# A change to a kernel

A Trainium2 kernel in Tile for eight cores. Each change is traced through the code before it is run; then its result is given, and at the end why.

## The inputs

From the reference program:

~~~python
D_MODEL = 1024
BATCH = 1
SEQ = 256
DEPTH = 1
HEAD_DIM = 64
NSA_KV_GROUPS = 2
NSA_HEADS = (D_MODEL // 2) // HEAD_DIM
NSA_HPG = NSA_HEADS // NSA_KV_GROUPS
NSA_WIDTH = NSA_HEADS * HEAD_DIM
NSA_BRANCHES = 3
CMP_BLOCK = 32
CMP_STRIDE = 16
CMP_HIDDEN = 256
SEL_BLOCK = 64
SEL_TOPN = 16
WINDOW = 512
DIFF_QK_DIM = 64
DIFF_V_DIM = 2 * DIFF_QK_DIM
DIFF_HEADS = (D_MODEL - NSA_WIDTH) // DIFF_V_DIM
DIFF_WIDTH = DIFF_HEADS * DIFF_V_DIM
MIX_WIDTH = NSA_WIDTH + DIFF_WIDTH
N_ATTN_HEADS = NSA_HEADS + DIFF_HEADS
OFF_NSA_KV = NSA_WIDTH
OFF_NSA_GATE = OFF_NSA_KV + NSA_BRANCHES * 2 * NSA_KV_GROUPS * HEAD_DIM
OFF_DIFF_Q = OFF_NSA_GATE + NSA_HEADS * NSA_BRANCHES
OFF_DIFF_K = OFF_DIFF_Q + DIFF_HEADS * 2 * DIFF_QK_DIM
OFF_DIFF_V = OFF_DIFF_K + DIFF_HEADS * 2 * DIFF_QK_DIM
IN_COLS = OFF_DIFF_V + DIFF_WIDTH
REL_BUCKETS = 32
REL_MAX_DIST = 128
PEER_HEADS = 8
PEER_NKEYS = 128
PEER_EXPERTS = PEER_NKEYS ** 2
PEER_TOPK = 16
PEER_QDIM = 256
QBLOCK = 128
def setup_float32(seed: int = 0) -> dict:
    key = jax.random.key(0)
    ks = jax.random.split(key, 22)
    f32 = jnp.float32
    L, D = DEPTH, D_MODEL
    def nrm(k, shape, sd):
        return sd * jax.random.normal(k, shape, f32)
    return {
        'x': nrm(ks[0], (BATCH, SEQ, D), 1.0),
        'c': nrm(ks[1], (BATCH, D), 1.0),
        'rel_bias': nrm(ks[2], (REL_BUCKETS, N_ATTN_HEADS), 0.5),
        'ada_w': nrm(ks[3], (L, D, 6 * D), 0.5 * D ** -0.5),
        'ada_b': nrm(ks[4], (L, 6 * D), 0.02),
        'norm1_g': 1.0 + nrm(ks[5], (L, D), 0.02),
        'norm2_g': 1.0 + nrm(ks[6], (L, D), 0.02),
        'w_in': nrm(ks[7], (L, D, IN_COLS), D ** -0.5),
        'w_out': nrm(ks[8], (L, MIX_WIDTH, D), MIX_WIDTH ** -0.5),
        'cmp_pos': nrm(ks[9], (L, 2, CMP_BLOCK, HEAD_DIM), 0.02),
        'cmp_w1': nrm(ks[10], (L, 2, CMP_BLOCK * HEAD_DIM, CMP_HIDDEN), (CMP_BLOCK * HEAD_DIM) ** -0.5),
        'cmp_w2': nrm(ks[11], (L, 2, CMP_HIDDEN, HEAD_DIM), CMP_HIDDEN ** -0.5),
        'lam_q1': nrm(ks[12], (L, DIFF_QK_DIM), 0.1),
        'lam_k1': nrm(ks[13], (L, DIFF_QK_DIM), 0.1),
        'lam_q2': nrm(ks[14], (L, DIFF_QK_DIM), 0.1),
        'lam_k2': nrm(ks[15], (L, DIFF_QK_DIM), 0.1),
        'diff_subln_g': 1.0 + nrm(ks[16], (L, DIFF_V_DIM), 0.02),
        'peer_wq': nrm(ks[17], (L, D, PEER_HEADS * PEER_QDIM), D ** -0.5),
        'peer_sub_keys': nrm(ks[18], (L, 2, PEER_NKEYS, PEER_QDIM // 2), (PEER_QDIM // 2) ** -0.5),
        'peer_u': nrm(ks[19], (L, PEER_EXPERTS, D), D ** -0.5),
        'peer_v': nrm(ks[20], (L, PEER_EXPERTS, D), 1.0),
        'final_g': 1.0 + nrm(ks[21], (D,), 0.02),
    }
def setup_float32(seed=0):
    import zlib
    import numpy as np
    out = dict(_drawn_inputs(seed))
    spreads = {}
    factors = {'norm1_g': 4.566,
     'cmp_pos': 22.009,
     'lam_q1': 2.972,
     'lam_q2': 21.916,
     'diff_subln_g': 19.554,
     'final_g': 7.544,
     'norm2_g': 3.745}
    for name, (base, spread) in spreads.items():
        noise = np.random.default_rng([zlib.crc32(name.encode()), seed]).standard_normal(out[name].shape)
        drawn = base * np.exp(spread * noise) if base else spread * noise
        out[name] = __import__('jax').numpy.asarray(drawn.astype(out[name].dtype))
    for name, factor in factors.items():
        out[name] = (out[name] * factor).astype(out[name].dtype)
    return out
def setup_inputs():
    return {k: jnp.asarray(v).astype(jnp.bfloat16) for k, v in setup_float32(0).items()}
~~~

## The kernel

This version passes the check below. Parts that the changes do not touch are left out, as marked.

~~~python
import math
import ml_dtypes
import numpy as np
import concourse.bass as bass
from concourse import mybir
A = mybir.AluOpType
F = mybir.ActivationFunctionType
X = mybir.AxisListType.X
BF = mybir.dt.bfloat16
F32 = mybir.dt.float32
I32 = mybir.dt.int32
CORES = ("core_a", "core_b", "hbm")
NEG = -1e30
def input_shard_spec():
    return {
        "c": (None, CORES),
        "ada_w": (None, CORES, None),
        "peer_u": (None, CORES, None),
        "peer_v": (None, CORES, None),
    }
def _consts():
    c = np.zeros((128, 128 * 4 + 2 + 512), np.float32)
# ... lines 23 to 35 left out
def _codes():
    t = [(a << 4) | b for a in range(2) for b in range(16)]
    t += [(a << 4) | b for a in (2, 3) for b in range(5)]
    t += [(a << 4) | b for a in range(4, 16) for b in range(3)]
    row = np.concatenate([np.arange(128), np.arange(128), np.array(t)]).astype(np.int32)
    return np.broadcast_to(row, (128, row.size)).copy()
LAM_INIT = 0.8 - 0.6 * math.exp(-0.3 * 0)
def kernel(tc, ins, outs):
    with tc.manual_schedule():
        _body(tc, ins, outs[0])
def _body(tc, ins, out):
    nc = tc.nc
    V, S, G, T, SY = nc.vector, nc.scalar, nc.gpsimd, nc.tensor, nc.sync
    mm = T.matmul
    cst = nc.inline_tensor(_consts(), name="cst")
    cstu = nc.inline_tensor(_codes(), name="cstu")
    gate = nc.dram_tensor("gate", [16, 1], F32)
    gateb = nc.dram_tensor("gateb", [16, 1], BF)
    dd = nc.dram_tensor("dtoep", [12, 512], BF)
    with tc.sbuf_pool(name="sb", bufs=1) as sb, tc.psum_pool(name="pa", bufs=4) as pa, tc.psum_pool(
        name="pb", bufs=2
    ) as pb, tc.psum_pool(name="pt", bufs=2) as ptp, tc.sbuf_pool(name="unp", bufs=2) as unp:
        def st(shape, dt, name, tag=None):
            return sb.tile(shape, dt, name=name, tag=tag or name)
        def PA(shape=(128, 512), dt=F32):
            return pa.tile(list(shape), dt, name="pa")
        def PB(shape=(128, 512), dt=F32):
            return pb.tile(list(shape), dt, name="pb")
        def PT(shape=(128, 1024), dt=BF):
            return ptp.tile(list(shape), dt, name="pt")
        cs = st([128, 514 + 512], BF, "cs")
        ccol = st([128, 1], BF, "ccol")
        xn = st([128, 2, 1024], BF, "xn", "xn")
# ... lines 69 to 71 left out
        S.dma_start(out=cs[:, 0:514], in_=cst[:, 0:514])
        SY.dma_start(out=ccol[:], in_=ins["c"].rearrange("o p -> p o"))
        xv = ins["x"].rearrange("o (j p) d -> p (o j) d", p=128)
        SY.dma_start(out=xn[:, 0], in_=xv[:, 0])
        SY.dma_start(out=ada1[:], in_=ins["ada_w"][0, :, 0:2048])
        SY.dma_start(out=xn[:, 1], in_=xv[:, 1])
        S.preload_act_table_set("natural_log_exp_and_others")
        S.dma_start(out=relx[0:32, :], in_=ins["rel_bias"][:, :])
        S.dma_start(out=cs[:, 514:1026], in_=cst[:, 514:1026])
        pid = SY.partition_id()
        pidG = G.partition_id()
        pidS = S.partition_id()
        ident, anti, iota, ones, vld, Eoh = (
            cs[:, 0:128], cs[:, 128:256], cs[:, 256:384], cs[:, 384:512], cs[:, 512:513], cs[:, 514:1026],
        )
        vrow = st([73, 128], BF, "vrow")
        G.dma_start(out=vrow[0:48, :], in_=ins["ada_b"].rearrange("o (k p) -> (o k) p", p=128))
        G.dma_start(out=vrow[48:56, :], in_=ins["norm1_g"].rearrange("o (k p) -> (o k) p", p=128))
        G.dma_start(out=vrow[56:64, :], in_=ins["norm2_g"].rearrange("o (k p) -> (o k) p", p=128))
        G.dma_start(out=vrow[64:72, :], in_=ins["final_g"].rearrange("(k p) -> k p", p=128))
        G.dma_start(out=vrow[72:73, :], in_=ins["diff_subln_g"][:, :])
        W = ins["w_in"].rearrange("o (k p) n -> p (o k) n", p=128)
        wa = st([128, 8, 963], BF, "wa", "wa")
        g64 = (pid // 4) * 64
        d128 = (pid // 2) * 128
        par = pid % 2
        def load_w(dst, n, src):
            SY.dma_start(out=wa[:, :, dst : dst + n], in_=W[:, :, bass.ds(src, n)])
        w1 = st([128, 16, 64], BF, "w1")
        posr = st([16, 128], BF, "posr")
        ada2 = st([128, 4096], BF, "ada2")
        w2 = st([64, 2, 4, 64], BF, "w2")
        xo = st([32, 1024], BF, "xo")
        woN = st([128, 4, 1024], BF, "woN")
        woD = st([128, 4, 1024], BF, "woD")
        wq = st([128, 8, 256], BF, "wq")
        skr = st([128, 2, 128], BF, "skr")
        codes = st([128, 256 + 78], I32, "codes")
        vv = st([128, 16, 1024], BF, "vv")
        U = ins["peer_u"].rearrange("o (n p) d -> p (o n) d", p=128)
        Vd = ins["peer_v"].rearrange("o (n p) d -> p (o n) d", p=128)
        ngate = iter(range(16))
        def hold(ap):
            i = next(ngate)
            SY.dma_start(out=(gate if ap.dtype == F32 else gateb)[i : i + 1, :], in_=ap)
        mod1 = st([128, 8, 16], F32, "mod1")
        mod2 = st([128, 8, 32], F32, "mod2")
# ... lines 119 to 121 left out
        H = st([128, 8, 8, 32], BF, "H")
        RT = [st([128, 3, 16], BF, f"RT{j}") for j in range(2)]
        GR = [st([128, 8, 256], BF, f"GR{j}") for j in range(2)]
        rR = [st([128, 8, 128], BF, f"rR{j}") for j in range(2)]
        fin = [st([128, 8, 128], BF, f"fin{j}") for j in range(2)]
        allb = [mod1, mod2, hidA, rN, rD, H, *RT, *GR, *rR, *fin]
        with tc.collective(replica_groups=[list(range(8))], shared_outs=[b[:] for b in allb], sems=len(allb)) as cc:
            sem = iter(cc.sems)
            def xchg(dst, src, **kw):
                s = next(sem)
                n = cc.remote_dma_broadcast_einops(dst, src, remote_sem=s, **kw)
                cc.wait_inc(s, n, acquire=[dst])
# ... lines 134 to 147 left out
            junk = st([128, 128], BF, "junk")
            hT = st([128, 8, 256], BF, "hT")
            rstd1 = st([128, 2], F32, "rstd1")
            XP = [PA() for _ in range(4)]
            def rsqrt(dst, src, tmp, scale):
                S.activation(tmp, src, F.Ln, scale=scale, bias=epst[:, 0:1])
                S.activation(dst, tmp, F.Exp, scale=-0.5)
            def xp(k):
                return XP[k // 2][:, (k % 2) * 256 : (k % 2) * 256 + 256]
            def x_half(j):
                S.activation(hT[:, 4 * j : 4 * j + 4].rearrange("p a b -> p (a b)"), xn[:, j], F.Square, accum_out=ss[:, j : j + 1])
                rsqrt(rstd1[:, j : j + 1], ss[:, j : j + 1], ss[:, j : j + 1], 1.0 / 1024)
                dhi = st([128, 128], BF, f"dhi{j}")
                dlo = st([128, 128], BF, f"dlo{j}")
                V.tensor_scalar_mul(dhi[:], ident, rstd1[:, j : j + 1])
                V.scalar_tensor_tensor(out=dlo[:], in0=ident, scalar=rstd1[:, j : j + 1], in1=dhi[:], op0=A.mult, op1=A.subtract)
                return dhi, dlo
            def x_mm(j, d, ks=range(8)):
                for k in ks:
                    for i in range(2):
                        mm(xp(k)[:, j * 128 : (j + 1) * 128], lhsT=xn[:, j, k * 128 : (k + 1) * 128], rhs=d[i][:], start=(i == 0), stop=(i == 1))
            wt = ptp.tile([128, 512], F32, name="pt")
            def warm(n):
                for _ in range(n):
                    mm(wt[:], lhsT=ident, rhs=cs[:, 0:512], start=True, stop=True)
            d0 = x_half(0)
            x_mm(0, d0, range(4))
            pm = PB()
            for n in range(16):
                mm(pm[:, 2 * n : 2 * n + 2], lhsT=ada1[:, n * 128 : (n + 1) * 128], rhs=sil[:], start=True, stop=True)
            pd = PB()
            mm(pd[0:12, :], lhsT=relx[:], rhs=Eoh[0:33, :], start=True, stop=True)
            dsb = st([12, 512], BF, "dsb")
            S.copy(dsb[:], pd[0:12, :])
            m1s = st([128, 16], F32, "m1s")
            V.reduce_sum(m1s[:], pm[:, 0:32].rearrange("p (j h) -> p j h", h=2), axis=X)
            xchg(mod1[:], m1s[:], repeat="R p f -> S p R f")
            G.dma_start(out=dd[:, :], in_=dsb[:])
            bN = st([128, 256], BF, "bN")
            base = dd[bass.ds(pidG, 1), 0:16]
            G.dma_start(out=bN[:], in_=bass.AP(dd, base.offset, [[1, 128], [1, 256]]))
            bD = st([128, 256], BF, "bD")
            base = dd[bass.ds(pidG // 2 + 8, 1), bass.ds((1 - pidG % 2) * 16, 16)]
            G.dma_start(out=bD[:], in_=bass.AP(dd, base.offset, [[32, 8], [1, 16], [1, 256]]))
            lamq = st([128, 4, 64], BF, "lamq")
            for i, n in enumerate(("lam_q1", "lam_k1", "lam_q2", "lam_k2")):
# ... lines 194 to 208 left out
            hold(m1s[0:1, 0:1])
            SY.dma_start(out=posr[:], in_=ins["cmp_pos"].rearrange("o v (a b) d -> (o v) a (b d)", b=2)[bass.ds(par, 1)].rearrange("v a f -> (v a) f"))
            load_w(128, 64, 768 + g64)
            load_w(192, 64, 1024 + g64)
            SY.dma_start(
                out=w1[:],
                in_=ins["cmp_w1"].rearrange("o v (a p) h -> p (o v) a h", p=128)[:, bass.ds(par, 1), :, bass.ds((pid // 2) * 64, 64)].rearrange("p v a h -> p (v a) h"),
            )
            load_w(256, 64, pid * 64)
# ... lines 218 to 222 left out
            load_w(448, 128, 2328 + d128)
            SY.dma_start(out=w2[:, 0], in_=ins["cmp_w2"][0, 0].rearrange("(q p) n -> p q n", p=64))
            SY.dma_start(out=w2[:, 1], in_=ins["cmp_w2"][0, 1].rearrange("(q p) n -> p q n", p=64))
            shA = st([128, 8], F32, "shA")
            a1 = st([128, 8], F32, "a1")
# ... lines 228 to 231 left out
            V.tensor_add(shA[:], m1r[:, 0:8], bT[:, 0:8])
            hL = st([128, 8, 256], BF, "hL")
            xf = st([128, 8, 256], F32, "xf", "woD")
            for k in range(8):
                if k % 2 == 0:
                    V.tensor_scalar(out=hT[:, k], in0=xp(k), scalar1=a1[:, k : k + 1], scalar2=shA[:, k : k + 1], op0=A.mult, op1=A.add)
                else:
                    S.activation(hT[:, k], xp(k), F.Identity, scale=a1[:, k : k + 1], bias=shA[:, k : k + 1])
            def xf_(*ks):
                for k in ks:
                    S.activation(xf[:, k], xp(k), F.Identity, scale=a1[:, k : k + 1], bias=shA[:, k : k + 1])
                    if k % 2 == 0:
                        G.tensor_tensor(out=hL[:, k], in0=xf[:, k], in1=hT[:, k], op=A.subtract)
            xf_(0, 1)
            def proj(c0, n=128, lo=False, pool=PA):
                p = pool()
                for k in range(8):
                    mm(p[0:n, 0:256], lhsT=wa[:, k, c0 : c0 + n], rhs=hT[:, k], start=(k == 0), stop=(k == 7 and not lo))
                for k in (0, 2, 4, 6, 1, 3, 5, 7) if lo else ():
                    mm(p[0:n, 0:256], lhsT=wa[:, k, c0 : c0 + n], rhs=hL[:, k], start=False, stop=(k == 7))
                return p
            tok = st([128, 2, 256], BF, "tok")
            p = proj(0, pool=PB)
            S.copy(tok[0:64, 0, :], p[0:64, 0:256])
            V.tensor_copy(tok[64:128, 0, 0:255], p[0:64, 1:256])
            S.copy(tok[0:64, 1, :], p[64:128, 0:256])
            V.tensor_copy(tok[64:128, 1, 0:255], p[64:128, 1:256])
            xf_(2)
            p = proj(128, pool=PB)
            kT = st([128, 256], BF, "kT")
            S.copy(kT[:], p[:, 0:256])
            pp_ = PT()
            T.transpose(pp_[:, 0:16], posr[:], ident[0:16, 0:16])
            posT = st([128, 16], BF, "posT")
            V.tensor_copy(posT[:], pp_[:, 0:16])
            ph = PB()
            for a in range(16):
                mm(ph[0:64, 0:30], lhsT=w1[:, a], rhs=tok[:, :, 2 * a : 2 * a + 225 : 16], start=(a == 0), stop=(a == 15))
            for a in range(16):
                mm(ph[0:64, 32:33], lhsT=w1[:, a], rhs=posT[:, a : a + 1], start=(a == 0), stop=(a == 15))
            p = proj(256, 64, pool=PB)
            qT = st([128, 256], BF, "qT")
            pb_ = st([64, 1], F32, "pb_")
# ... lines 275 to 281 left out
            V.tensor_scalar_max(hu[:], hu[:], -50.0)
            S.activation(hu[:], hu[:], F.Exp, scale=-2.0 * math.sqrt(2.0 / math.pi))
            V.tensor_scalar_add(hu[:], hu[:], 1.0)
            V.reciprocal(hu[:], hu[:])
            hid = st([64, 30], BF, "hid")
            V.tensor_mul(hid[:], hu[:], hx[:])
            xchg(hidA[:], hid[:], repeat="R p f -> S p R f")
            S.mul(qT[0:64, :], p[0:64, 0:256], 0.125)
            V.tensor_scalar_mul(qT[64:128, :], p[0:64, 0:256], 0.125)
            xf_(3, 4, 5, 6, 7)
            for k in (1, 3, 5, 7):
                V.tensor_sub(hL[:, k], xf[:, k], hT[:, k])
            hold(hu[0:1, 0:1])
            SY.dma_start(out=ada2[:], in_=ins["ada_w"][0, :, 2048:6144])
            SY.dma_start(out=xo[:], in_=ins["x"][0, bass.ds(pid * 32, 32), :])
            SY.dma_start(out=woN[:], in_=ins["w_out"][0, 0:512].rearrange("(h p) n -> p h n", p=128))
            SY.dma_start(out=woD[:], in_=ins["w_out"][0, 512:1024].rearrange("(h p) n -> p h n", p=128))
            un0 = st([128, 2, 1024], BF, "un0", "xn")
            SY.dma_start(out=un0[:], in_=U[:, 0:2])
            un1 = unp.tile([128, 2, 1024], BF, name="un")
            SY.dma_start(out=un1[:], in_=U[:, 2:4])
            def maxes(segs, name):
                nm = st([128, len(segs)], F32, name + "m")
                for i, (ap, w) in enumerate(segs):
                    V.tensor_reduce(out=nm[:, i : i + 1], in_=ap, axis=X, op=A.max, negate=True)
                return nm
            def exps(segs, nm, name):
                sm = st([128, len(segs)], F32, name + "s")
                P = []
                for i, (ap, w) in enumerate(segs):
                    pt = st([128, w], BF, f"{name}p{i}")
                    S.activation(pt[:], ap, F.Exp, bias=nm[:, i : i + 1], accum_out=sm[:, i : i + 1])
                    P.append(pt)
                V.reciprocal(sm[:], sm[:])
                return P, sm
            def diag(scal, name):
                d = st([128, 128], BF, name)
                V.tensor_scalar_mul(d[:], ident, scal)
                return d
            def nsa_logits(j):
                w = 128 * (j + 1)
                L = [PA(), PA()]
                for b in range(2):
                    mm(L[b][:, 0:w], lhsT=anti, rhs=bN[:, 128 - 128 * j : 256], start=True, stop=False)
                    mm(L[b][:, 0:w], lhsT=qT[b * 64 : (b + 1) * 64, j * 128 : (j + 1) * 128], rhs=kT[b * 64 : (b + 1) * 64, 0:w], start=False, stop=True)
                return [(L[b][:, 0:w], w) for b in range(2)]
            pN = PB()
            def nsa_coef(j, sm):
                c = st([128, 2], F32, f"cf{j}")
                V.tensor_mul(c[:], sm[:], gt[:, j, 1:3])
                return [diag(c[:, i : i + 1], f"dn{j}{i}") for i in range(2)]
            def nsa_pt(j, P, dgn):
                pp = PA()
                for b in range(2):
                    for s in range(j + 1):
                        c = b * (j + 1) + s
                        mm(pp[:, c * 128 : (c + 1) * 128], lhsT=P[b][:, s * 128 : (s + 1) * 128], rhs=dgn[b][:], start=True, stop=True)
                pT_ = st([128, 256 * (j + 1)], BF, f"pT{j}")
                S.copy(pT_[:], pp[:, 0 : 256 * (j + 1)])
                return pT_
            def nsa_o(j, pT_):
                for b in range(2):
                    for s in range(j + 1):
                        c = b * (j + 1) + s
                        mm(pN[:, j * 128 : (j + 1) * 128], lhsT=vn[:, s, b * 128 : (b + 1) * 128], rhs=pT_[:, c * 128 : (c + 1) * 128], start=(c == 0), stop=False)
            s1 = nsa_logits(1)
            m1 = maxes(s1, "n1")
            s0 = nsa_logits(0)
            P1, sm1 = exps(s1, m1, "n1")
            m0 = maxes(s0, "n0")
            P0, sm0 = exps(s0, m0, "n0")
            p = proj(579, 128, True)
            dkT = st([128, 256], F32, "dkT")
            V.tensor_copy(dkT[:], p[:, 0:256])
            p = proj(707, 128, True)
            dqT = st([128, 8, 16], F32, "dqT")
            S.mul(
                dqT[:].unsqueeze(2),
                p[:, 0:256].rearrange("p (s q i) -> p s q i", s=8, q=2)[:, :, bass.ds(pidS % 2, 1), :],
                0.125,
            )
            lp = st([128, 2, 64], F32, "lp")
            V.tensor_mul(lp[:], lamq[:, 0::2, :], lamq[:, 1::2, :])
            ls = st([128, 2], F32, "ls")
            V.reduce_sum(ls[:], lp[:], axis=X)
            S.activation(ls[:], ls[:], F.Exp)
            nlam = st([128, 1], F32, "nlam")
            V.tensor_sub(nlam[:], ls[:, 1:2], ls[:, 0:1])
            V.tensor_scalar_add(nlam[:], nlam[:], -LAM_INIT)
            LD = [PA(), PA()]
            for m in range(2):
                mm(LD[m][:, 0:256], lhsT=anti, rhs=bD[:], start=True, stop=False)
                mm(LD[m][:, 0:256], lhsT=dqT[m * 64 : (m + 1) * 64].rearrange("p s i -> p (s i)"), rhs=dkT[m * 64 : (m + 1) * 64, :], start=False, stop=True)
            vn = st([128, 2, 384], BF, "vn")
            gt = st([128, 2, 3], F32, "gt")
            for j in range(2):
                p = PA()
                for k in range(8):
                    mm(p[:, 0:259], lhsT=hT[:, k, j * 128 : (j + 1) * 128], rhs=wa[:, k, 320:579], start=(k == 0), stop=(k == 7))
                V.tensor_scalar_max(gt[:, j], p[:, 256:259], -80.0)
                V.tensor_copy(
                    vn[:, j, 0:256].rearrange("p (b u d) -> p b u d", b=2, u=2),
                    p[:, 0:128].rearrange("p (b d) -> p b d", b=2).unsqueeze(2).to_broadcast([128, 2, 2, 64]),
                )
                S.copy(vn[:, j, 256:384], p[:, 128:256])
            S.activation(gt[:], gt[:], F.Exp, scale=-1.0)
            V.tensor_scalar_add(gt[:], gt[:], 1.0)
            V.reciprocal(gt[:], gt[:])
            V.tensor_mul(gt[:, 0, 0:1], gt[:, 0, 0:1], vld)
            dg1 = nsa_coef(1, sm1)
            dg0 = nsa_coef(0, sm0)
            sd = [(LD[m][:, 0:256], 256) for m in range(2)]
            md_ = maxes(sd, "dif")
            PD, smd = exps(sd, md_, "dif")
            V.tensor_mul(smd[:, 1:2], smd[:, 1:2], nlam[:])
            dg = [diag(smd[:, m : m + 1], f"dg{m}") for m in range(2)]
            pT1 = nsa_pt(1, P1, dg1)
            pT0 = nsa_pt(0, P0, dg0)
            pk = PB()
            for q in range(4):
                mm(pk[0:64, 0:30], lhsT=w2[:, 0, q], rhs=hidA[:, 2 * q, :], start=(q == 0), stop=(q == 3))
# ... lines 403 to 405 left out
            kc = st([64, 15], BF, "kc")
            S.copy(kc[:], pk[0:64, bass.ds((pidS // 4) * 15, 15)])
            vc = st([15, 128], BF, "vc")
            for u in range(2):
                S.copy(vc[:, u * 64 : (u + 1) * 64], pk[0:15, bass.ds((pidS // 4) * 64 + 64, 64)])
            pq = PA()
            for s in range(2):
                for m in range(2):
                    mm(pq[:, s * 128 : (s + 1) * 128], lhsT=PD[m][:, s * 128 : (s + 1) * 128], rhs=dg[m][:], start=(m == 0), stop=(m == 1))
            Lc = PA()
            for j in range(2):
                nb = 7 + 8 * j
                mm(Lc[:, j * 16 : j * 16 + nb], lhsT=anti, rhs=bN[:, 159 - 128 * j : 256 : 16], start=True, stop=False)
                mm(Lc[:, j * 16 : j * 16 + nb], lhsT=qT[0:64, j * 128 : (j + 1) * 128], rhs=kc[:, 0:nb], start=False, stop=True)
            pdT = st([128, 256], BF, "pdT")
            V.tensor_copy(pdT[:], pq[:, 0:256])
# ... lines 422 to 426 left out
            nsa_o(1, pT1)
            po = PA()
            for s in range(2):
                mm(po[:, 0:128], lhsT=pdT[:, s * 128 : (s + 1) * 128], rhs=vn[:, s, 256:384], start=(s == 0), stop=(s == 1))
# ... lines 431 to 434 left out
            V.tensor_copy(od[:], po[:, 0:128])
            pc_ = PB()
            for j in range(2):
                nb = 7 + 8 * j
                mm(pc_[0:nb, j * 128 : (j + 1) * 128], lhsT=Pc[j][:, 0:nb], rhs=dgc[j][:], start=True, stop=True)
            pTc = st([15, 256], BF, "pTc")
            V.tensor_copy(pTc[0:7, 0:128], pc_[0:7, 0:128])
            V.tensor_copy(pTc[:, 128:256], pc_[0:15, 128:256])
            mm(pN[:, 128:256], lhsT=vc[:, :], rhs=pTc[:, 128:256], start=False, stop=True)
            nsa_o(0, pT0)
            mm(pN[:, 0:128], lhsT=vc[0:7, :], rhs=pTc[0:7, 0:128], start=False, stop=True)
            sN = st([128, 8, 32], BF, "sN")
            S.copy(sN[:].rearrange("p s t -> p (s t)"), pN[:, 0:256])
            xchg(rN[:], sN[:], rearrange="R p S t -> S p R t")
            dgo = diag(so[:, 0:1], "dgo")
            pz = PA()
            mm(pz[:, 0:128], lhsT=od[:], rhs=dgo[:], start=True, stop=True)
            sD = st([128, 8, 16], BF, "sD")
            V.tensor_scalar_mul(sD[:], pz[:, 0:128].rearrange("p (s i) -> p s i", s=8), subg[:, 0:1])
            xchg(rD[:], sD[:], rearrange="R p S t -> S p R t")
            pm2 = PB()
            for n in range(32):
                mm(pm2[:, 2 * n : 2 * n + 2], lhsT=ada2[:, n * 128 : (n + 1) * 128], rhs=sil[:], start=True, stop=True)
            m2s = st([128, 32], F32, "m2s")
            V.reduce_sum(m2s[:], pm2[:, 0:64].rearrange("p (j h) -> p j h", h=2), axis=X)
# ... lines 460 to 465 left out
            def bk(ap, n=32):
                return ap.unsqueeze(2).to_broadcast([128, 8, n])
            def bt(ap, n=32):
                return ap.unsqueeze(1).to_broadcast([128, 8, n])
            uT = st([128, 16, 8, 128], BF, "uT")
            unw = st([128, 4, 2, 1024], BF, "unw", "wa")
            un = [un0[:], un1[:]] + [unw[:, i] for i in range(4)]
            hold(rD[0:1, 0, 0:1])
            SY.dma_start(out=wq[:], in_=ins["peer_wq"].rearrange("o (k p) n -> p (o k) n", p=128)[:, :, bass.ds(pid * 256, 256)])
            SY.dma_start(out=skr[:], in_=ins["peer_sub_keys"].rearrange("o v k d -> k (o v) d"))
            for i in range(2, 5):
                SY.dma_start(out=un[i], in_=U[:, 2 * i : 2 * i + 2])
            def u_transpose(e, eng=None):
                pu = PT()
                for k in range(8):
                    T.transpose(pu[:, k * 128 : (k + 1) * 128], un[e // 2][:, e % 2, k * 128 : (k + 1) * 128], ident)
                dst = uT[:, e].rearrange("p k t -> p (k t)")
                if eng is V:
                    V.tensor_copy(dst, pu[:])
                else:
                    S.copy(dst, pu[:])
            def u_pair(i, ev=None):
                u_transpose(2 * i, ev or V)
                u_transpose(2 * i + 1, S)
            iotaR = st([128, 128, 16], BF, "iotaR", "hT")
            V.tensor_copy(iotaR[:], iota.unsqueeze(2).to_broadcast([128, 128, 16]))
            u_pair(0)
            u_pair(1)
            rN2 = st([128, 4, 32], BF, "rN2")
            V.tensor_copy(rN2[0:64], rN[0:64, 0::2, :])
            S.copy(rN2[64:128], rN[64:128, 1::2, :])
            md = st([128, 32], F32, "md")
            V.reduce_sum(md[:], mod2[:].rearrange("p r f -> p f r"), axis=X)
            V.tensor_add(md[:], md[:], bT[:, 16:48])
            gA, shF, gF = md[:, 0:8], md[:, 8:16], md[:, 24:32]
            a2 = st([128, 8], F32, "a2")
            V.tensor_scalar_add(a2[:], md[:, 16:24], 1.0)
            V.tensor_mul(a2[:], a2[:], vt[:, 56:64])
            pw = PB()
            for c in range(8):
                d = pw[:, c * 32 : (c + 1) * 32]
                for h in range(4):
                    mm(d, lhsT=woN[:, h, c * 128 : (c + 1) * 128], rhs=rN2[:, h], start=(h == 0), stop=False)
                for h in range(4):
                    mm(d, lhsT=woD[:, h, c * 128 : (c + 1) * 128], rhs=rD[:, 2 * h : 2 * h + 2].rearrange("p a b -> p (a b)"), start=False, stop=(h == 3))
            u_pair(2)
            x1 = st([128, 8, 32], F32, "x1")
            V.tensor_mul(x1[:], pw[:, 0:256].rearrange("p (k t) -> p k t", k=8), bk(gA))
            V.tensor_add(x1[:], x1[:], xoT[:])
            def colnorm(xx, name, n):
                sq = st([128, 8, n], BF, name + "q")
                V.tensor_mul(sq[:], xx, xx)
                pn = PB()
                for k in range(8):
                    mm(pn[:, 0:n], lhsT=ones, rhs=sq[:, k], start=(k == 0), stop=(k == 7))
                r = st([128, n], F32, name + "r")
                rsqrt(r[:], pn[:, 0:n], r[:], 1.0 / 1024)
                return r
            r2 = colnorm(x1[:], "n2", 32)
            h2 = st([128, 8, 32], F32, "h2")
            V.tensor_mul(h2[:], x1[:], bk(a2[:]))
            V.tensor_mul(h2[:], h2[:], bt(r2[:]))
            hs = st([128, 8, 32], BF, "hs")
            V.tensor_add(hs[:], h2[:], bk(shF))
            xchg(H[:], hs[:], repeat="R p k t -> S p R k t")
            u_pair(3)
            u_pair(4)
            hold(H[0:1, 7, 7, 31:32])
            SY.dma_start(out=codes[:], in_=cstu[:, :])
            un6 = unp.tile([128, 2, 1024], BF, name="un")
            un7 = st([128, 2, 1024], BF, "un7", "xn")
            un += [un6[:], un7[:]]
            for i in range(5, 8):
                SY.dma_start(out=un[i], in_=U[:, 2 * i : 2 * i + 2])
            for i in range(1):
                SY.dma_start(out=vv[:, 2 * i : 2 * i + 2], in_=Vd[:, 2 * i : 2 * i + 2])
            psk = PT()
            skT = st([128, 2, 128], BF, "skT")
            for p_ in range(2):
                T.transpose(psk[:, p_ * 128 : (p_ + 1) * 128], skr[:, p_], ident)
            V.tensor_copy(skT[:].rearrange("p a b -> p (a b)"), psk[:, 0:256])
            qp = st([128, 2, 2, 8, 16], BF, "qp")
            for p_ in range(2):
                pq_ = PB()
                for k in range(8):
                    mm(pq_[:, 0:256], lhsT=wq[:, k, p_ * 128 : (p_ + 1) * 128], rhs=H[:, :, k, :], start=(k == 0), stop=(k == 7))
                V.tensor_copy(qp[:, p_].rearrange("p j r i -> p r j i"), pq_[:, 0:256].rearrange("p (r j i) -> p r j i", r=8, j=2))
            act = st([128, 16, 256], BF, "act", "ada2")
            def uphase(e2):
                p = PA()
                for i in range(2):
                    for k in range(8):
                        mm(p[:, i * 256 : (i + 1) * 256], lhsT=uT[:, 2 * e2 + i, k], rhs=H[:, :, k, :], start=(k == 0), stop=(k == 7))
                S.activation(act[:, 2 * e2 : 2 * e2 + 2].rearrange("p a t -> p (a t)"), p[:], F.Gelu_apprx_tanh)
            iota16 = iota[:, 0:16]
            psb = []
            for j in range(2):
                p = PB()
                for p_ in range(2):
                    mm(p[:, p_ * 128 : (p_ + 1) * 128], lhsT=qp[:, p_, j].rearrange("p r i -> p (r i)"), rhs=skT[:, p_], start=True, stop=True)
                psb.append(p)
            zs = []
            rts_ = []
            def topk(j):
                v16 = st([128, 2, 16], F32, f"v16{j}")
                w_ = st([128, 2, 128], F32, f"w_{j}", ("ada1", "w1")[j])
                w2_ = st([128, 2, 128], F32, f"w2_{j}", ("w2", "xo")[j])
                yield
                V.scalar_tensor_tensor(out=w_[:].rearrange("p a b -> p (a b)").bitcast(I32), in0=psb[j][:, 0:256].bitcast(I32), scalar=-128, in1=codes[:, 0:256], op0=A.bitwise_and, op1=A.bitwise_or)
                for p_ in range(2):
                    yield
# ... lines 577 to 584 left out
                for o, a0, na, nb in ((0, 0, 2, 16), (32, 2, 2, 5), (42, 4, 12, 3)):
                    yield
                    V.tensor_tensor(
                        out=cand[:, o : o + na * nb].rearrange("p (a b) -> p a b", b=nb),
                        in0=v16[:, 0, a0 : a0 + na].unsqueeze(2).to_broadcast([128, na, nb]),
                        in1=v16[:, 1, 0:nb].unsqueeze(1).to_broadcast([128, na, nb]),
                        op=A.add,
                    )
                yield
                V.scalar_tensor_tensor(out=cand[:].bitcast(I32), in0=cand[:].bitcast(I32), scalar=-256, in1=codes[:, 256:334], op0=A.bitwise_and, op1=A.bitwise_or)
                cw = st([128, 78], F32, f"cw{j}")
                best = st([128, 16], F32, f"best{j}")
# ... lines 597 to 618 left out
                rt = st([128, 3, 16], BF, f"rt{j}")
                zs.append(z)
                oh = st([128, 2, 16, 16], BF, f"oh{j}")
                yield
                V.tensor_tensor(out=oh[:], in0=abf[:, 0:2].unsqueeze(3).to_broadcast([128, 2, 16, 16]), in1=iota16.unsqueeze(1).unsqueeze(1).to_broadcast([128, 2, 16, 16]), op=A.is_equal)
                yield
                V.tensor_mul(oh[:], oh[:], abf[:, 2:4].unsqueeze(2).to_broadcast([128, 2, 16, 16]))
                yield
                with nc.allow_low_precision("small exact integers"):
# ... lines 628 to 631 left out
                V.tensor_scalar_mul(rt[:, 2], be[:], z[:, 0:1])
                rts_.append(rt)
            def run(*gens):
                live = list(gens)
                while live:
                    for g in list(live):
                        try:
                            next(g)
                        except StopIteration:
                            live.remove(g)
            def steps(g, n):
                for _ in range(n):
                    next(g)
            def send_rt(j, rt):
                prt = PT()
                for q in range(3):
                    T.transpose(prt[0:16, q * 128 : (q + 1) * 128], rt[:, q], ident)
                rts = st([16, 3, 8, 16], BF, f"rts{j}")
                S.copy(rts[:].rearrange("k q s i -> k (q s i)"), prt[0:16, 0:384])
                xchg(RT[j][:], rts[:], rearrange="R k q S i -> S (R k) q i")
            late = st([128, 2, 2, 2048], BF, "late", "wa")
            wv = late[:, 0].rearrange("p j (e r i) -> p j e r i", e=16, r=8)
            o1 = late[:, 1, 0].rearrange("p (c t) -> p c t", t=16)
            o2 = late[:, 1, 1].rearrange("p (c t) -> p c t", t=16)
            GS = [st([128, 8, 16, 16], BF, f"GS{j}", ("xn", "hL")[j]) for j in range(2)]
            def onehots(j):
                def b(q):
                    return RT[j][:, q, :].unsqueeze(1).to_broadcast([128, 128, 16])
                V.tensor_tensor(out=o2, in0=iotaR[:], in1=b(1), op=A.is_equal)
                V.tensor_tensor(out=o1, in0=iotaR[:], in1=b(0), op=A.is_equal)
                V.tensor_tensor(out=o1, in0=o1, in1=b(2), op=A.mult)
            def gates_mm(j):
                for i4 in range(4):
                    pg = PB()
                    for i in range(4):
                        t = i4 * 4 + i
                        mm(pg[:, i * 128 : (i + 1) * 128], lhsT=o2[:, :, t], rhs=o1[:, :, t], start=True, stop=True)
                    S.copy(GS[j][:].rearrange("p s e t -> p t (s e)")[:, i4 * 4 : i4 * 4 + 4, :], pg[:].rearrange("p (t c) -> p t c", t=4))
                xchg(GR[j][:], GS[j][:].rearrange("p s e t -> p s (e t)"), rearrange="R p S f -> S p R f")
            def load_v(lo, hi, ap):
                hold(ap)
                for i in range(lo, hi):
                    SY.dma_start(out=vv[:, 2 * i : 2 * i + 2], in_=Vd[:, 2 * i : 2 * i + 2])
            t0, t1 = topk(0), topk(1)
            steps(t0, 8)
            while not rts_:
                next(t0, None)
                next(t1, None)
            send_rt(0, rts_[0])
            run(t1)
            load_v(1, 3, zs[0][0:1, :])
            u_pair(5, S)
            send_rt(1, rts_[1])
            S.preload_act_table_set("gelu_apprx_tanh_and_others")
            for e2 in range(4):
                uphase(e2)
            u_pair(6, S)
            load_v(3, 8, zs[1][0:1, :])
            onehots(0)
            uphase(4)
            u_pair(7, S)
            uphase(5)
            gates_mm(0)
            onehots(1)
            uphase(6)
            uphase(7)
            gates_mm(1)
            acv = act[:].rearrange("p e (r j i) -> p e r j i", r=8, j=2)
            sR = [st([128, 8, 8, 16], BF, f"sR{j}", ("woN", "woD")[j]) for j in range(2)]
            def weigh(j):
                gr = GR[j][:].rearrange("p r (e i) -> p e r i", e=16)
                for e in range(0, 16, 4):
                    V.tensor_mul(wv[:, j, e : e + 4], acv[:, e : e + 4, :, j, :], gr[:, e : e + 4])
            def vphase(j):
                p = [PA(), PA()]
                for e in range(16):
                    for d in range(8):
                        mm(p[d // 4][:, (d % 4) * 128 : (d % 4 + 1) * 128], lhsT=vv[:, e, d * 128 : (d + 1) * 128], rhs=wv[:, j, e].rearrange("p r i -> p (r i)"), start=(e == 0 and d % 4 == 0), stop=(e == 15 and d % 4 == 3))
                for h in range(2):
                    (S.copy, V.tensor_copy)[h](
                        sR[j][:, :, h * 4 : h * 4 + 4, :].rearrange("p s d i -> p d s i"),
                        p[h][:].rearrange("p (d s i) -> p d s i", d=4, s=8),
                    )
                xchg(rR[j][:], sR[j][:].rearrange("p s d t -> p s (d t)"), rearrange="R p S f -> S p R f")
            def final(j):
                pf = PB()
                for r in range(8):
                    mm(pf[:, 0:128], lhsT=ident, rhs=rR[j][:, r], start=(r == 0), stop=(r == 7))
# ... lines 720 to 732 left out
                for h in range(2):
                    (SY, S)[h].dma_start(out=ov[j][:, 4 * h : 4 * h + 4], in_=fin[j][:, 4 * h : 4 * h + 4])
            weigh(0)
            S.preload_act_table_set("natural_log_exp_and_others")
            vphase(0)
            weigh(1)
# ... lines 739 to 742 left out
~~~

## The check

Each version is built for the chip and then run in the instruction-level simulator with its race detector on. The run must end, and the outputs must be finite and agree with the reference within bounds. A version can fail by a data race, a semaphore race, a deadlock, NaN or inf, wrong values, a read of memory that it has not written, or a refusal by the build. The simulator fills memory that was never written with NaN and refuses most reads of bytes that still belong to an earlier tile. Tile gives a tile its slot at its first write; tiles of one tag take their slots in the order in which the code first writes them, while other ready work may be reordered; a deadlock over slots is found when the kernel is built.

## Change 1, to the kernel above

~~~diff
--- before.py
+++ after.py
@@ -178,9 +178,9 @@
             pd = PB()
             mm(pd[0:12, :], lhsT=relx[:], rhs=Eoh[0:33, :], start=True, stop=True)
             dsb = st([12, 512], BF, "dsb")
-            S.copy(dsb[:], pd[0:12, :])
             m1s = st([128, 16], F32, "m1s")
             V.reduce_sum(m1s[:], pm[:, 0:32].rearrange("p (j h) -> p j h", h=2), axis=X)
+            V.tensor_copy(dsb[:], pd[0:12, :])
             xchg(mod1[:], m1s[:], repeat="R p f -> S p R f")
             G.dma_start(out=dd[:, :], in_=dsb[:])
             bN = st([128, 256], BF, "bN")
@@ -243,23 +243,24 @@
                     if k % 2 == 0:
                         G.tensor_tensor(out=hL[:, k], in0=xf[:, k], in1=hT[:, k], op=A.subtract)
             xf_(0, 1)
-            def proj(c0, n=128, lo=False, pool=PA):
+            def proj(c0, n=128, pool=PA, more=False):
                 p = pool()
                 for k in range(8):
-                    mm(p[0:n, 0:256], lhsT=wa[:, k, c0 : c0 + n], rhs=hT[:, k], start=(k == 0), stop=(k == 7 and not lo))
-                for k in (0, 2, 4, 6, 1, 3, 5, 7) if lo else ():
-                    mm(p[0:n, 0:256], lhsT=wa[:, k, c0 : c0 + n], rhs=hL[:, k], start=False, stop=(k == 7))
+                    mm(p[0:n, 0:256], lhsT=wa[:, k, c0 : c0 + n], rhs=hT[:, k], start=(k == 0), stop=(k == 7 and not more))
                 return p
+            def proj_lo(p, c0):
+                for k in (0, 2, 4, 6, 1, 3, 5, 7):
+                    mm(p[:, 0:256], lhsT=wa[:, k, c0 : c0 + 128], rhs=hL[:, k], start=False, stop=(k == 7))
             tok = st([128, 2, 256], BF, "tok")
             p = proj(0, pool=PB)
             S.copy(tok[0:64, 0, :], p[0:64, 0:256])
             V.tensor_copy(tok[64:128, 0, 0:255], p[0:64, 1:256])
             S.copy(tok[0:64, 1, :], p[64:128, 0:256])
             V.tensor_copy(tok[64:128, 1, 0:255], p[64:128, 1:256])
-            xf_(2)
             p = proj(128, pool=PB)
             kT = st([128, 256], BF, "kT")
             S.copy(kT[:], p[:, 0:256])
+            xf_(2, 3, 4, 5, 6, 7)
             pp_ = PT()
             T.transpose(pp_[:, 0:16], posr[:], ident[0:16, 0:16])
             posT = st([128, 16], BF, "posT")
@@ -288,18 +289,18 @@
             xchg(hidA[:], hid[:], repeat="R p f -> S p R f")
             S.mul(qT[0:64, :], p[0:64, 0:256], 0.125)
             V.tensor_scalar_mul(qT[64:128, :], p[0:64, 0:256], 0.125)
-            xf_(3, 4, 5, 6, 7)
             for k in (1, 3, 5, 7):
                 V.tensor_sub(hL[:, k], xf[:, k], hT[:, k])
+            pdk = proj(579, 128, PB, True)
+            pdq = proj(707, 128, PB, True)
             hold(hu[0:1, 0:1])
+            un0 = st([128, 2, 1024], BF, "un0", "xn")
+            SY.dma_start(out=un0[:], in_=U[:, 0:2])
             SY.dma_start(out=ada2[:], in_=ins["ada_w"][0, :, 2048:6144])
             SY.dma_start(out=xo[:], in_=ins["x"][0, bass.ds(pid * 32, 32), :])
             SY.dma_start(out=woN[:], in_=ins["w_out"][0, 0:512].rearrange("(h p) n -> p h n", p=128))
             SY.dma_start(out=woD[:], in_=ins["w_out"][0, 512:1024].rearrange("(h p) n -> p h n", p=128))
-            un0 = st([128, 2, 1024], BF, "un0", "xn")
-            SY.dma_start(out=un0[:], in_=U[:, 0:2])
             un1 = unp.tile([128, 2, 1024], BF, name="un")
-            SY.dma_start(out=un1[:], in_=U[:, 2:4])
             def maxes(segs, name):
                 nm = st([128, len(segs)], F32, name + "m")
                 for i, (ap, w) in enumerate(segs):
@@ -325,7 +326,6 @@
                     mm(L[b][:, 0:w], lhsT=anti, rhs=bN[:, 128 - 128 * j : 256], start=True, stop=False)
                     mm(L[b][:, 0:w], lhsT=qT[b * 64 : (b + 1) * 64, j * 128 : (j + 1) * 128], rhs=kT[b * 64 : (b + 1) * 64, 0:w], start=False, stop=True)
                 return [(L[b][:, 0:w], w) for b in range(2)]
-            pN = PB()
             def nsa_coef(j, sm):
                 c = st([128, 2], F32, f"cf{j}")
                 V.tensor_mul(c[:], sm[:], gt[:, j, 1:3])
@@ -350,14 +350,14 @@
             P1, sm1 = exps(s1, m1, "n1")
             m0 = maxes(s0, "n0")
             P0, sm0 = exps(s0, m0, "n0")
-            p = proj(579, 128, True)
+            proj_lo(pdk, 579)
             dkT = st([128, 256], F32, "dkT")
-            V.tensor_copy(dkT[:], p[:, 0:256])
-            p = proj(707, 128, True)
+            V.tensor_copy(dkT[:], pdk[:, 0:256])
+            proj_lo(pdq, 707)
             dqT = st([128, 8, 16], F32, "dqT")
             S.mul(
                 dqT[:].unsqueeze(2),
-                p[:, 0:256].rearrange("p (s q i) -> p s q i", s=8, q=2)[:, :, bass.ds(pidS % 2, 1), :],
+                pdq[:, 0:256].rearrange("p (s q i) -> p s q i", s=8, q=2)[:, :, bass.ds(pidS % 2, 1), :],
                 0.125,
             )
             lp = st([128, 2, 64], F32, "lp")
@@ -388,6 +388,7 @@
             V.tensor_scalar_add(gt[:], gt[:], 1.0)
             V.reciprocal(gt[:], gt[:])
             V.tensor_mul(gt[:, 0, 0:1], gt[:, 0, 0:1], vld)
+            pN = PB()
             dg1 = nsa_coef(1, sm1)
             dg0 = nsa_coef(0, sm0)
             sd = [(LD[m][:, 0:256], 256) for m in range(2)]
@@ -473,7 +474,8 @@
             hold(rD[0:1, 0, 0:1])
             SY.dma_start(out=wq[:], in_=ins["peer_wq"].rearrange("o (k p) n -> p (o k) n", p=128)[:, :, bass.ds(pid * 256, 256)])
             SY.dma_start(out=skr[:], in_=ins["peer_sub_keys"].rearrange("o v k d -> k (o v) d"))
-            for i in range(2, 5):
+            SY.dma_start(out=codes[:], in_=cstu[:, :])
+            for i in range(1, 4):
                 SY.dma_start(out=un[i], in_=U[:, 2 * i : 2 * i + 2])
             def u_transpose(e, eng=None):
                 pu = PT()
@@ -488,9 +490,8 @@
                 u_transpose(2 * i, ev or V)
                 u_transpose(2 * i + 1, S)
             iotaR = st([128, 128, 16], BF, "iotaR", "hT")
-            V.tensor_copy(iotaR[:], iota.unsqueeze(2).to_broadcast([128, 128, 16]))
+            G.tensor_copy(iotaR[:], iota.unsqueeze(2).to_broadcast([128, 128, 16]))
             u_pair(0)
-            u_pair(1)
             rN2 = st([128, 4, 32], BF, "rN2")
             V.tensor_copy(rN2[0:64], rN[0:64, 0::2, :])
             S.copy(rN2[64:128], rN[64:128, 1::2, :])
@@ -508,7 +509,6 @@
                     mm(d, lhsT=woN[:, h, c * 128 : (c + 1) * 128], rhs=rN2[:, h], start=(h == 0), stop=False)
                 for h in range(4):
                     mm(d, lhsT=woD[:, h, c * 128 : (c + 1) * 128], rhs=rD[:, 2 * h : 2 * h + 2].rearrange("p a b -> p (a b)"), start=False, stop=(h == 3))
-            u_pair(2)
             x1 = st([128, 8, 32], F32, "x1")
             V.tensor_mul(x1[:], pw[:, 0:256].rearrange("p (k t) -> p k t", k=8), bk(gA))
             V.tensor_add(x1[:], x1[:], xoT[:])
@@ -528,14 +528,13 @@
             hs = st([128, 8, 32], BF, "hs")
             V.tensor_add(hs[:], h2[:], bk(shF))
             xchg(H[:], hs[:], repeat="R p k t -> S p R k t")
-            u_pair(3)
-            u_pair(4)
+            u_pair(1)
+            u_pair(2)
             hold(H[0:1, 7, 7, 31:32])
-            SY.dma_start(out=codes[:], in_=cstu[:, :])
             un6 = unp.tile([128, 2, 1024], BF, name="un")
             un7 = st([128, 2, 1024], BF, "un7", "xn")
             un += [un6[:], un7[:]]
-            for i in range(5, 8):
+            for i in range(4, 8):
                 SY.dma_start(out=un[i], in_=U[:, 2 * i : 2 * i + 2])
             for i in range(1):
                 SY.dma_start(out=vv[:, 2 * i : 2 * i + 2], in_=Vd[:, 2 * i : 2 * i + 2])
@@ -653,7 +652,7 @@
             wv = late[:, 0].rearrange("p j (e r i) -> p j e r i", e=16, r=8)
             o1 = late[:, 1, 0].rearrange("p (c t) -> p c t", t=16)
             o2 = late[:, 1, 1].rearrange("p (c t) -> p c t", t=16)
-            GS = [st([128, 8, 16, 16], BF, f"GS{j}", ("xn", "hL")[j]) for j in range(2)]
+            GS = [st([128, 8, 16, 16], BF, f"GS{j}", ("woN", "hL")[j]) for j in range(2)]
             def onehots(j):
                 def b(q):
                     return RT[j][:, q, :].unsqueeze(1).to_broadcast([128, 128, 16])
@@ -677,25 +676,30 @@
             while not rts_:
                 next(t0, None)
                 next(t1, None)
+            run(t1)
+            S.preload_act_table_set("gelu_apprx_tanh_and_others")
+            uphase(0)
+            uphase(1)
+            u_pair(3, S)
             send_rt(0, rts_[0])
-            run(t1)
-            load_v(1, 3, zs[0][0:1, :])
+            u_pair(4, S)
+            send_rt(1, rts_[1])
+            load_v(1, 5, RT[1][0:1, 0, 0:1])
+            uphase(2)
+            uphase(3)
             u_pair(5, S)
-            send_rt(1, rts_[1])
-            S.preload_act_table_set("gelu_apprx_tanh_and_others")
-            for e2 in range(4):
-                uphase(e2)
-            u_pair(6, S)
-            load_v(3, 8, zs[1][0:1, :])
             onehots(0)
             uphase(4)
+            uphase(5)
+            u_pair(6, S)
+            gates_mm(0)
+            load_v(5, 6, GR[0][0:1, 0, 0:1])
             u_pair(7, S)
-            uphase(5)
-            gates_mm(0)
             onehots(1)
             uphase(6)
             uphase(7)
             gates_mm(1)
+            load_v(6, 8, GR[1][0:1, 0, 0:1])
             acv = act[:].rearrange("p e (r j i) -> p e r j i", r=8, j=2)
             sR = [st([128, 8, 8, 16], BF, f"sR{j}", ("woN", "woD")[j]) for j in range(2)]
             def weigh(j):
~~~

### Trace

1. The diff, hunk by hunk.
 - `dsb` copy moves from `S.copy` to `V.tensor_copy`, after `m1s`; it reads PSUM `pd` (tag pb).
 - `proj` loses `lo` and gains `more`; `proj_lo` holds the eight `hL` matmuls; `xf_(3..7)` moves up and `xf_(2)` down, behind `kT`.
 - `pdk`, `pdq` open in PB before the logits; the `un0` load moves ahead of `ada2`; the `un1` load leaves this place.
 - `pN = PB()` moves behind the gate code; `dkT` and `dqT` read `pdk` and `pdq`.
 - `codes` and `un[1..3]` load after `hold(rD)`; `iotaR` moves to GpSimd; the `u_pair` calls shift.
 - `un[4..7]` load after `hold(H)`.
 - `GS0` moves from tag xn to woN.
 - The tail is reordered; `load_v` is now (1,5), (5,6), (6,8), gated on `RT[1]`, `GR[0]`, `GR[1]`.

2. `dsb`. `V.tensor_copy(dsb[:], pd[0:12, :])` reads PSUM fp32 and writes SBUF bf16. The Trainium skill's PSUM page lets VectorE read PSUM, and one PSUM input is within its limit. `G.dma_start(out=dd[:, :], in_=dsb[:])` still follows the write, so the data dependency is the same with another producer. Closed.

3. Arguments of `proj`. `proj(579, 128, PB, True)` binds c0, n, pool, more. `proj(707, 128, PB, True)` does the same; the other printed calls use `pool=PB` by keyword. With `more`, matmul k=0 has start and k=7 has no stop. `proj_lo` continues with start=False in order 0,2,4,6,1,3,5,7, and its last k is 7, so the stop falls on the last matmul. All 16 terms enter, as before.

4. Can another group destroy the open sums in `pdk` and `pdq`? The PSUM page says a `first_mm` clears a whole bank on its quadrants, so sharing a bank would be fatal. Each PB tile is 512 fp32, one bank, and the two are different tiles. Between opening and `proj_lo` the printed matmuls go to `L` (PA) only. `pd`, `pm` and the two token projections are finished and read earlier. No foreign start reaches either bank.

5. Does PB, with two slots, run out? First writes in order: proj(0), proj(128), `ph`, proj(256), `pdk`, `pdq`, `pk`, `pN`, `pc_`. `pdk` and `pdq` need `ph` and proj(256) free. The readers of the latter are `S.mul(qT...)` and the `V.tensor_scalar_mul`, both earlier in code; the readers of `ph` are in left-out lines 275–281, ahead of `hid`, whose exchange precedes `pdk`. `pk` comes after `V.tensor_copy(dkT...)` and the `dqT` multiply, which free both slots. The first write of `pN` is `nsa_o(1, pT1)`, after `pk`; `pc_` then takes the slot of `pk`, freed by the `kc` and `vc` copies (lines 403–405 and 422–426 are left out). Had `pN` taken a slot while `pdk` and `pdq` were live there would be a jam, but its first write is later. Closed. `nsa_o` names `pN` only when called, and the assignment precedes the call.

6. PA, four slots. `XP` holds all four until `xf_` has read them; `xf_(3..7)` is now earlier, and `xf_(2..7)` stands before `nsa_logits(1)`. Then four `L` tiles; `LD` takes the two of s1, freed by `exps(s1...)`; the two gate tiles take those of s0. The two `proj` tiles are gone from PA, so the demand falls.

7. `hL` and `xf`. Even k are written by GpSimd inside `xf_`, odd k by V: `V.tensor_sub(hL[:, k]...)`. Both stand before `proj_lo`, and `xf_` covers 0,1 and 2–7, all eight. `xf` shares woD; the `woD` load comes after all the subtractions in code. On S, `xf_(2..7)` waits only for `XP`, finished long before, so it cannot block the `posT` or `ph` chain in a cycle.

8. The `un` tiles. `un0` (tag xn) waits for the readers of `xn`, all in `x_half` and `x_mm`. `un[1]` is `un1`, loaded in `range(1, 4)` at i=1, before `u_pair(1)`. Tag wa goes `wa`, `unw`, `late`; `un[2]` is the first write of `unw`, after the last `wa` readers in code (`proj_lo(pdq)`, then the gate matmuls at 320:579). i=2..3 load `un[2..3]`; the later range(4, 8) loads `un[4]`, `un[5]`, `un6`, `un7`. All eight are loaded once. `un7` takes xn after `u_pair(0)`, which is earlier.

9. Is `late` written before `unw` is read out? `onehots(0)` is its first write. The pairs on `unw` are 2, 3, 4, 5, and `u_pair(5, S)` stands immediately before `onehots(0)`. Pairs 6 and 7 read `un6` and `un7`, which are elsewhere. One place later would have made a slot cycle; as written it closes.

10. `uT` before `uphase`. Pairs 0,1,2 precede uphase 0 and 1; pair 3 precedes uphase(3); pair 4 uphase(4); pair 5 uphase(5); pair 6 and pair 7 precede uphase 6 and 7. All sixteen `uT[:, e]` are written before their matmuls.

11. `GS0` in tag woN. Order: `woN` (8 KiB), `GS0` (8·16·16·2 = 4 KiB), `sR0` (2 KiB); the slot does not grow. Under the old tag xn, `GS0` would have followed `un7`, which `u_pair(7)` now reads after `gates_mm(0)`; since `GS0` is written in `gates_mm(0)`, the retag avoids that cycle. `woN` is last read by `pw`, much earlier.

12. Can `sR0` overwrite `GS0` while the exchange still sends it? This reuse is new: `cc.wait_inc` for `GR[0]` proves arrivals from others, not that this core's send has finished reading. `remote_dma_broadcast_einops(dst, src...)` is given the source tile, and Tile's release of a tile depends on all its accessors, the send included. `sR0` gets its slot at its first write in `vphase(0)`, after that release. `weigh(0)`, 128 matmuls and `vv` loads held on `GR[1]` also lie between, though distance proves nothing. The release dependency is what closes it.

13. `iotaR` on GpSimd: SBUF bf16 in and out, a broadcast read, values 0..127 exact in bf16. It never touches PSUM. It takes the `hT` slot after the gate matmuls; nothing these wait for lies behind it on the GpSimd queue. Port sharing with VectorE costs time only. `onehots` reads it through a tracked dependency.

14. Holds and deadlock across cores. Each hold takes one of 16 rows: printed ones are m1s, hu, rD, H and three in `load_v`, seven. `RT` and `GR` are bf16, so `gateb` is chosen, and each operand is [1, 1]. `load_v(1, 5)` waits for `RT[1]`, which needs only `send_rt(1)` on every core; `GR[0]` and `GR[1]` need `gates_mm`. None needs `vv`, which only `vphase` reads. The `un4..7` loads precede these holds on SY. The ranges 0–1, 1–5, 5–6, 6–8 cover all of `vv`. The `xchg` call order is unchanged, so `sems` pair as before.

15. `topk` and tables. `steps(t0, 8)` puts t0 ahead, so `rts_[0]` is j=0; `run(t1)` appends j=1 before `send_rt(1, rts_[1])`. The gelu preload comes after `run(t1)`, and only copies and Gelu follow on S until the next preload. Parts of `topk` are left out. `codes` is loaded earlier, into its own tag, before `topk`.

16. Weighing: no step leads to a failure. The riskiest new access is the `sR0` write into the slot from which `GS0` is sent; the accessor-based release of `GS0` closes it. Next is `late` after `u_pair(5, S)`, closed by position. The forecast is a pass, with the remaining doubt on that remote send and the unprinted lines.

Verdict before the run: it passes the check (chance of passing: 86 in 100).

### Result

The version passed the check.

## Why change 1 passed

A near version deadlocked:

~~~text
concourse.bass_interp.DeadlockException: Deadlock detected!
Tile pb_1219 (needed by I-1220, InstMatmult from kernel.py::667) is waiting for a slot of tag 'pb' (without tag= or offset=, a tile's tag is its name) of pool 'pb' (bufs=2); all of that tag's slots are held by pb_1207, pb_1213.
Tile GS0_916 (needed by I-1212, InstTensorCopy from kernel.py::668) is waiting for a slot of tag 'xn' of pool 'sb' (bufs=1); all of that tag's slots are held by un7_876.
If the tiles on a line above must be live at the same time, raise bufs= for their tag or give some of them another tag.
[cut]
~~~

From that version to this one:

~~~diff
--- before.py
+++ after.py
@@ -653,5 +653,5 @@
             o1 = late[:, 1, 0].rearrange("p (c t) -> p c t", t=16)
             o2 = late[:, 1, 1].rearrange("p (c t) -> p c t", t=16)
-            GS = [st([128, 8, 16, 16], BF, f"GS{j}", ("xn", "hL")[j]) for j in range(2)]
+            GS = [st([128, 8, 16, 16], BF, f"GS{j}", ("woN", "hL")[j]) for j in range(2)]
             def onehots(j):
                 def b(q):
~~~

The easiest place to break was the slot of `GS[0]`. Rules: a tile of a bufs=1 tag gets its slot only once the previous holder is released (Tile and the message), and `tc.manual_schedule()` likely keeps each queue in printed order.

In the change, `gates_mm(0)` precedes `u_pair(7, S)`, whose transposes are the last readers of `un7`, in tag xn. With `GS0` in xn, the near version closed a cycle: the first `S.copy` into `GS[j]` (I-1212) waits for xn, held by `un7_876`. That copy frees the first `pg`, so the third, `pb_1219` (matmul I-1220), finds both pb slots held by `pb_1207` and `pb_1213`. The numbers fit: tile 1207, four matmuls, copy 1212, tile 1213, four matmuls, a copy, tile 1219. The transposes of `u_pair(7, S)` stand behind I-1220 on the tensor queue, so `un7` is never released; the part of the message shown does not print this last link.

The line that holds is `("woN", "hL")[j]`: `woN` is last read by the `pw` matmuls, long before `gates_mm(0)`. Before change 1, xn was safe because `u_pair(7, S)` stood before `gates_mm(0)`.

On a chip. No chip run of this version is shown, and a pass in the simulator leaves that open.

The trace in hindsight. The forecast was right. Step 11 decided it: it says that the old tag xn would have put `GS0` behind `un7` and that "the retag avoids that cycle", which the near version's message confirms.

Step 6 and the other counts hold: 4 KiB for `GS0`, 2 KiB for `sR0`, 128 matmuls per `vphase`, seven printed holds. Step 7 is false in "waits only for `XP`": the activations also read `a1` and `shA`; `xf_(0, 1)` read both earlier, so its conclusion stands. Step 9 is false in "One place later would have made a slot cycle": directly behind `onehots(0)`, the transposes of `u_pair(5, S)` and their copies on S would still wait for nothing on the vector queue, so `unw` would be released; the cycle needs them behind the matmuls of `gates_mm(0)`, which read `o1` and `o2`.

Step 16 put the `sR0` reuse above the retag; the pass shows no race there in the simulator. Steps 5 and 15 rest partly on left-out lines. Step 13's claim about the GpSimd queue is partly a guess, since the sends' queue is not printed.

To carry over. When a reader of a single-slot tile is moved behind the first write of the next tile of that tag, check whether the reader's queue must first pass work that waits for that write, here through a two-slot PSUM tag.
